# A change to a kernel

A Trainium2 kernel in Tile for eight cores. Each change is traced through the code before it is run; then its result is given, and at the end why.

## The inputs

From the reference program:

~~~python
D_MODEL = 2048
BATCH = 1
SEQ = 256
DEPTH = 1
CHUNK = 64
Q_BLOCK = 128
FOX_HEADS = 8
FOX_HEAD_DIM = 128
DIFF_HEADS = 8
DIFF_QK_DIM = 64
DIFF_HEAD_DIM = 2 * DIFF_QK_DIM
ROPE_DIM = DIFF_QK_DIM // 4
ROPE_THETA = 500000.0
D_FF = 5504
CONV_WIDTH = 3
EPS = 1e-6
NEG_INF = -1e30
FOX_W = FOX_HEADS * FOX_HEAD_DIM
DIFF_W = DIFF_HEADS * DIFF_HEAD_DIM
MIX_W = FOX_W + DIFF_W
IN_COLS = 3 * FOX_W + FOX_HEADS + 3 * DIFF_W
kernel_name = "hybrid_fox_diffattn_convffn"
_drawn_inputs = setup_float32
def setup_float32(seed: int = 0) -> dict:
    key = jax.random.key(0)
    ks = jax.random.split(key, 20)
    f32 = jnp.float32
    nrm = lambda k, shape, s: jax.random.normal(k, shape, f32) * s
    gain = lambda k, shape: 1.0 + 0.02 * jax.random.normal(k, shape, f32)
    return {
        "x": jax.random.normal(ks[0], (BATCH, SEQ, D_MODEL), f32),
        "norm1_g": gain(ks[1], (DEPTH, D_MODEL)),
        "w_in": nrm(ks[2], (DEPTH, D_MODEL, IN_COLS), D_MODEL ** -0.5),
        "b_forget": 3.0 + 0.5 * jax.random.normal(ks[3], (DEPTH, FOX_HEADS), f32),
        "fox_q_g": gain(ks[4], (DEPTH, FOX_HEAD_DIM)),
        "fox_k_g": gain(ks[5], (DEPTH, FOX_HEAD_DIM)),
        "diff_q_g": gain(ks[6], (DEPTH, DIFF_QK_DIM)),
        "diff_k_g": gain(ks[7], (DEPTH, DIFF_QK_DIM)),
        "lam_q1": nrm(ks[8], (DEPTH, DIFF_QK_DIM), 0.1),
        "lam_k1": nrm(ks[9], (DEPTH, DIFF_QK_DIM), 0.1),
        "lam_q2": nrm(ks[10], (DEPTH, DIFF_QK_DIM), 0.1),
        "lam_k2": nrm(ks[11], (DEPTH, DIFF_QK_DIM), 0.1),
        "diff_subln_g": gain(ks[12], (DEPTH, DIFF_HEAD_DIM)),
        "w_out": nrm(ks[13], (DEPTH, MIX_W, D_MODEL), MIX_W ** -0.5),
        "norm2_g": gain(ks[14], (DEPTH, D_MODEL)),
        "w_up": nrm(ks[15], (DEPTH, D_MODEL, 2 * D_FF), D_MODEL ** -0.5),
        "conv_w": nrm(ks[16], (DEPTH, CONV_WIDTH, 2 * D_FF), CONV_WIDTH ** -0.5),
        "conv_b": nrm(ks[17], (DEPTH, 2 * D_FF), 0.02),
        "w_down": nrm(ks[18], (DEPTH, D_FF, D_MODEL), D_FF ** -0.5),
    }
def setup_float32(seed=0):
    import zlib
    import numpy as np
    out = dict(_drawn_inputs(seed))
    spreads = {}
    factors = {'norm1_g': 2.754,
     'fox_q_g': 8.0,
     'fox_k_g': 8.0,
     'diff_q_g': 4.749,
     'diff_k_g': 5.14,
     'lam_k1': 8.0,
     'lam_q2': 8.0,
     'diff_subln_g': 5.8,
     'norm2_g': 4.179,
     'conv_b': 4.385}
    for name, (base, spread) in spreads.items():
        noise = np.random.default_rng([zlib.crc32(name.encode()), seed]).standard_normal(out[name].shape)
        drawn = base * np.exp(spread * noise) if base else spread * noise
        out[name] = __import__('jax').numpy.asarray(drawn.astype(out[name].dtype))
    for name, factor in factors.items():
        out[name] = (out[name] * factor).astype(out[name].dtype)
    return out
def setup_inputs():
    return {k: jnp.asarray(v).astype(jnp.bfloat16) for k, v in setup_float32(0).items()}
~~~

## The kernel

This version passes the check below. Parts that the changes do not touch are left out, as marked.

~~~python
import numpy as np
import ml_dtypes
import concourse.bass as bass
from concourse import mybir
F32 = mybir.dt.float32
BF = mybir.dt.bfloat16
HF = mybir.dt.float16
ALU = mybir.AluOpType
ACTF = mybir.ActivationFunctionType
AX = mybir.AxisListType
ET = mybir.EngineType
GROUP = [list(range(8))]
EPS = 1e-6
S8 = ("core_a", "core_b", "hbm")
def input_shard_spec():
    return {
# ... lines 17 to 22 stand in the diff
    cf = np.zeros((2, 128, NF), np.float32)
    cb = np.zeros((2, 128, 256), np.float32)
    p = np.arange(128)
    inv = 500000.0 ** (-np.arange(0, 16, 2, dtype=np.float32) / np.float32(16))
    for t in range(2):
        fox = 1.0 if t == 0 else 0.0
        nm = np.zeros(128) if t == 0 else ((p % 64) < 16).astype(np.float32)
        cf[t, :, 0] = fox
        cf[t, :, 1] = 1 - fox
        cf[t, :, 2] = fox * 128 ** -0.5
        cf[t, :, 3] = (1 - fox) * 64 ** -0.5
        cf[t, :, 4] = 1.0 if t == 0 else (p < 64)
        cf[t, :, 5] = 0.0 if t == 0 else (p >= 64)
        cf[t, :, 6] = (1 / 128 if t == 0 else 1 / 64) ** 0.5
        cf[t, :, 7] = EPS
        cf[t, :, 8] = nm
        cf[t, :, 9] = 1 - nm
        cf[t, :, 10] = -0.5 * (1 - fox)
        cf[t, :, 11] = 1.0
        for b in range(2):
            ang = (p + 128 * b).astype(np.float32)[:, None] * inv[None, :]
            cf[t, :, 16 + 16 * b : 24 + 16 * b] = np.cos(ang) if t else 1.0
            cf[t, :, 24 + 16 * b : 32 + 16 * b] = np.sin(ang) if t else 0.0
        cf[t, :, 12] = -fox
# ... lines 47 to 50 left out
    return cf, cb.astype(ml_dtypes.bfloat16), np.eye(128, dtype=ml_dtypes.bfloat16), np.eye(128, dtype=np.float16)
def _pb(ap, n):
    return ap[0:1, :].broadcast_to([128, n])
def kernel(tc, ins, outs):
    nc = tc.nc
    V, A, P, T, SP = nc.vector, nc.scalar, nc.gpsimd, nc.tensor, nc.sync
    x, w_in, w_out = ins["x"], ins["w_in"], ins["w_out"]
    w_up, w_down, out = ins["w_up"], ins["w_down"], outs[0]
    cf_np, cb_np, id_np, idh_np = _tables()
    cf_d = nc.inline_tensor(cf_np, name="cfconst")
    cb_d = nc.inline_tensor(cb_np, name="cbconst")
    id_d = nc.inline_tensor(id_np, name="idconst")
    idh_d = nc.inline_tensor(idh_np, name="idhconst")
    def rsq(dst, src, eps, scale=-0.5):
        A.activation(dst, src, ACTF.Ln, bias=eps)
        return A.activation(dst, dst, ACTF.Exp, scale=scale)
    def sync_after(inst, prev):
        tc.add_manual_dep(inst, prev.name, mybir.DependencyInfo(mybir.DependencyClass.Sync, mybir.DependencyReason.DATA), reason="pace")
    with tc.sbuf_pool(name="sb", bufs=1) as sb, tc.tile_pool(name="ps", bufs=2, space=bass.MemoryType.PSUM) as ps:
        def st(shape, dt, name):
# ... lines 71 to 109 stand in the diff
        ldw(8, 8, 2)
        prow = st([1, 640], BF, "prow")
        def ldrow(lst):
            for nm, o, n in lst:
                P.dma_start(out=prow[:, o : o + n], in_=ins[nm][0:1, :])
        ldrow([("fox_q_g", 0, 128), ("fox_k_g", 128, 128), ("diff_q_g", 256, 64), ("diff_k_g", 320, 64)])
        ldrow([("lam_q1", 384, 64), ("lam_k1", 448, 64), ("lam_q2", 512, 64), ("lam_k2", 576, 64)])
        subr = st([128, 1], BF, "subr")
        P.dma_start(out=subr[:], in_=ins["diff_subln_g"][0, :].rearrange("(p o) -> p o", o=1))
# ... lines 119 to 133 stand in the diff
            i = SP.dma_start(out=out_, in_=in_)
# ... lines 135 to 156 stand in the diff
        V.memset(onesb[:], 1.0)
        onef = st([1, 1], F32, "onef")
        V.memset(onef[:], 1.0)
        def warm(n):
# ... lines 161 to 171 stand in the diff
        epe = st([128, 1], F32, "epe")
# ... lines 173 to 179 stand in the diff
        SS = st([128, 2, 2, 16], HF, "SS")
        Gr = st([128, 2, 16], F32, "Gr")
        gsub = st([128, 1], F32, "gsub")
        U = st([128, 128], F32, "U")
        kT = st([128, 2, 256], HF, "kT")
        vS = st([128, 2, 256], HF, "vS")
        lf = st([128, 2, 2], F32, "lf")
        Ms = [st([128, 8, 2, 128], HF, f"M{b}") for b in range(2)]
        Xs = [[st([128, 8, 128], HF, f"X{b}{h}") for h in range(2)] for b in range(2)]
        x1 = [st([128, 2, 128], HF, f"x1{b}") for b in range(2)]
        R2 = [st([128, 128], F32, f"R2{b}") for b in range(2)]
        vb = st([128, 6, 2, 258], BF, "vb")
        cvf = st([128, 4, 11], F32, "cvf")
        wl = st([128, 16, 112], BF, "wl")
        act = [[st([128, 2, 128], BF, f"act{b}{g}") for g in range(3)] for b in range(2)]
        ATw = sb.tile([128, 4, 8, 2, 128], BF, name="ATw", tag="wq")
# ... lines 196 to 230 stand in the diff
            for j in range(2):
                s_f, s_d = (ffs, dds) if j == 0 else (fl, dl)
                V.tensor_scalar(G[:, j].rearrange("p (a b) -> p a b", a=2), pg[:, 256 + 64 * j : 320 + 64 * j].unsqueeze(1).broadcast_to([128, 2, 64]), s_d, None, ALU.mult)
                V.scalar_tensor_tensor(G[:, j], pg[:, 128 * j : 128 * j + 128], s_f, G[:, j], ALU.mult, ALU.add)
            V.tensor_scalar(Gr[:], G[:, :, 0:16], dl, fl, ALU.mult, ALU.add)
            for b in range(2):
                cs = cf[:, 16 + 16 * b : 24 + 16 * b].unsqueeze(1).broadcast_to([128, 2, 8])
                sn = cf[:, 24 + 16 * b : 32 + 16 * b].unsqueeze(1).broadcast_to([128, 2, 8])
                for hh in range(2):
                    P.tensor_tensor(CC[:, b, :, 8 * hh : 8 * hh + 8], Gr[:, :, 8 * hh : 8 * hh + 8], cs, ALU.mult)
                    P.tensor_tensor(SS[:, b, :, 8 * hh : 8 * hh + 8], Gr[:, :, 8 * hh : 8 * hh + 8], sn, ALU.mult)
            P.tensor_copy(out=U[:], in_=cb[:, 128:256])
            P.tensor_scalar(gsub[:], subr[:], 0.8, dl, ALU.mult, ALU.mult)
            P.tensor_scalar(gsub[:], gsub[:], fl, None, ALU.add)
        def gains_col():
            pt = pst([128, 2], F32, "s")
            for j in range(2):
                T.matmul(pt[:, j : j + 1], G[0:1, j], onef[:], start=(j == 0), stop=True, skip_group_check=True)
            V.tensor_scalar(gcol[:, 0:2], pt[:], omc, nmc, ALU.mult, ALU.add)
            V.tensor_scalar(gcol[:, 2:3], gcol[:, 0:1], m0, None, ALU.mult)
            V.tensor_scalar(gcol[:, 3:4], gcol[:, 0:1], m1, None, ALU.mult)
        ls = st([128, 4], F32, "ls")
# ... lines 253 to 259 stand in the diff
            V.tensor_reduce(ls[:, 0:2], lp[:], AX.X, ALU.add)
        def lam_b():
            A.activation(ls[:, 2:4], ls[:, 0:2], ACTF.Exp)
        def lam_c():
            V.scalar_tensor_tensor(nl[:], ls[:, 3:4], -0.2, ls[:, 2:3], ALU.add, ALU.subtract)
            V.tensor_scalar(cco[:, 1:2], nl[:], dl, None, ALU.mult)
        class Blk:
            pass
        B_ = [Blk(), Blk()]
        for b in range(2):
# ... lines 270 to 273 left out
            z.y = st([128, 512], HF, f"y{b}")
            z.t1 = st([128, 2, 4, 16], HF, f"t1{b}")
            z.t2 = st([128, 2, 4, 16], HF, f"t2{b}")
            z.z = st([128, 2], F32, f"z{b}")
            z.za = st([128, 2], F32, f"za{b}")
            z.qm = st([128, 2, 2, 128], HF, f"qm{b}")
            z.pr = st([128, 2, 2, 128 * (b + 1)], HF, f"pr{b}")
            z.mx = st([128, 4], F32, f"mx{b}")
            z.sm = st([128, 4], F32, f"sm{b}")
            z.dg = st([128, 4, 128], HF, f"dg{b}")
            z.aT = st([128, 2, b + 1, 128], HF, f"aT{b}")
            z.so = st([128, 2, 128], BF, f"so{b}")
            z.rs = st([128, 2, 128], F32, f"rs{b}")
            z.mo = st([128, 2, 128], HF, f"mo{b}")
            z.xg = st([128, 2, 128], HF, f"xg{b}")
            z.sx = st([128, 2, 128], BF, f"sx{b}")
            z.srow = st([1, 128], BF, f"srow{b}")
            z.sall = st([1, 8, 128], BF, f"sall{b}")
            z.s = [None, None]
            z.o = [None, None]
            z.xp = [None, None]
        def sqs(b):
            z = B_[b]
            for j in range(2):
                js = slice(256 * j, 256 * j + 256)
                A.activation(z.sq[:, js], qks[b][:, js], ACTF.Square, scale=ssc)
                V.tensor_reduce(z.ss[:, 4 * j : 4 * j + 4], z.sq[:, js].rearrange("p (g d) -> p g d", d=64), AX.X, ALU.add)
            sv, sev = (t[:].rearrange("p (g c) -> p g c", c=2) for t in (z.ss, z.se))
            for c in range(2):
                V.scalar_tensor_tensor(sev[:, :, c], sv[:, :, 1 - c], fl, sv[:, :, c], ALU.mult, ALU.add)
        def ses(b):
            rsq(B_[b].se[:], B_[b].se[:], epr[:, b : b + 1])
        def ynorm(b, part=None):
            z = B_[b]
            if part != 1:
                for j in range(2):
                    js = slice(256 * j, 256 * j + 256)
                    V.tensor_tensor(z.y[:, js].rearrange("p (g d) -> p g d", d=64), qks[b][:, js].rearrange("p (g d) -> p g d", d=64),
                                    z.se[:, 4 * j : 4 * j + 4].unsqueeze(2).broadcast_to([128, 4, 64]), ALU.mult)
            if part != 0:
                yv = z.y[:].rearrange("p (j g d) -> p j g d", j=2, d=64)
                bc = lambda t: t[:, b].unsqueeze(2).broadcast_to([128, 2, 4, 16])
                V.tensor_tensor(z.t1[:], yv[:, :, :, 0:16], bc(CC), ALU.mult)
                V.tensor_tensor(z.t2[:], yv[:, :, :, 0:16], bc(SS), ALU.mult)
                V.tensor_tensor(yv[:, :, :, 0:8], z.t1[:, :, :, 0:8], z.t2[:, :, :, 8:16], ALU.subtract)
                V.tensor_tensor(yv[:, :, :, 8:16], z.t1[:, :, :, 8:16], z.t2[:, :, :, 0:8], ALU.add)
        pvs = [None, None]
        def vp(b, k0, k1):
# ... lines 322 to 335 stand in the diff
            V.scalar_tensor_tensor(z.za[:], z.z[:], -1.0, z.z[:], ALU.mult, ALU.min)
        def za(b):
            z = B_[b]
            A.activation(z.za[:], z.za[:], ACTF.Exp)
            A.activation(z.za[:], z.za[:], ACTF.Ln, bias=one)
        def zf(b):
            z = B_[b]
            V.scalar_tensor_tensor(lf[:, b], z.z[:], 0.0, z.za[:], ALU.min, ALU.subtract)
        def ytr(b):
            z = B_[b]
            z.ptk = pst([128, 2, 128], HF, "t")
            z.ptq = pst([128, 2, 128], HF, "t")
            for i in (2, 3, 0, 1):
                T.transpose((z.ptk if i > 1 else z.ptq)[:, i % 2], z.y[:, i * 128 : (i + 1) * 128], identh[:])
        def qkm(b):
            z = B_[b]
            A.activation(kT[:, :, b * 128 : (b + 1) * 128], z.ptk[:], ACTF.Copy, scale=gcol[:, 1:2])
            V.tensor_scalar(z.qm[:, 0], z.ptq[:], gcol[:, 2:3], None, ALU.mult)
            V.tensor_scalar(z.qm[:, 1], z.ptq[:], gcol[:, 3:4], None, ALU.mult)
        def scores(b, h):
            z = B_[b]
            kn = 128 * (b + 1)
            s = z.s[h] = pst([128, 2, kn], F32, "s")
            T.matmul(s[:, 0, 0:128], lf[:, 0, h : h + 1].broadcast_to([128, 128]), U[:], start=True, stop=False, skip_group_check=True)
            if b:
                T.matmul(s[:, 0, 128:256], lf[:, 0, h : h + 1].broadcast_to([128, 128]), nfx.broadcast_to([128, 128]), start=False, stop=False, skip_group_check=True)
                T.matmul(s[:, 0, 128:256], lf[:, 1, h : h + 1].broadcast_to([128, 128]), U[:], start=False, stop=False, skip_group_check=True)
            for c in range(2):
                T.matmul(s[:, c], z.qm[:, c, h], kT[:, h, 0:kn], start=False, stop=False, skip_group_check=True)
            T.matmul(s[:, :, kn - 128 : kn], ident[:], cb[:, 0:128].unsqueeze(1).broadcast_to([128, 2, 128]), start=False, stop=True, skip_group_check=True)
        def smax(b, h):
            z = B_[b]
            V.tensor_reduce(z.mx[:, 2 * h : 2 * h + 2], z.s[h][:], AX.X, ALU.max, negate=True)
        def sexp(b, h):
            z = B_[b]
            for c in range(2):
                i = 2 * h + c
                A.activation(z.pr[:, h, c], z.s[h][:, c], ACTF.Exp, bias=z.mx[:, i : i + 1], accum_out=z.sm[:, i : i + 1])
        def sdiag(b, h):
            z = B_[b]
            hs = slice(2 * h, 2 * h + 2)
            V.reciprocal(z.sm[:, hs], z.sm[:, hs])
            V.tensor_scalar(z.dg[:, 2 * h], identh[:], z.sm[:, 2 * h : 2 * h + 1], None, ALU.mult)
            V.tensor_scalar(z.dg[:, 2 * h + 1], identh[:], z.sm[:, 2 * h + 1 : 2 * h + 2], cco[:, 1:2], ALU.mult, ALU.mult)
        def pam(b, h):
            z = B_[b]
            z.pa = pst([128, b + 1, 128], F32, "x")
            for kb in range(b + 1):
                for c in range(2):
                    T.matmul(z.pa[:, kb], z.pr[:, h, c, kb * 128 : (kb + 1) * 128], z.dg[:, 2 * h + c], start=(c == 0), stop=(c == 1), skip_group_check=True)
            A.activation(z.aT[:, h], z.pa[:], ACTF.Copy)
        def av(b, h):
            z = B_[b]
            z.o[h] = pst([128, 128], F32, "s")
            for kb in range(b + 1):
                T.matmul(z.o[h][:], vS[:, kb, h * 128 : (h + 1) * 128], z.aT[:, h, kb], start=(kb == 0), stop=(kb == b))
            A.activation(z.so[:, h], z.o[h][:], ACTF.Square, scale=128 ** -0.5)
        def pnm(b, h):
            z = B_[b]
            z.pn = getattr(z, "pn", [None, None])
            z.pn[h] = pst([128, 128], F32, "t")
            T.matmul(z.pn[h][:], onesb[:], z.so[:, h], start=True, stop=True)
            A.activation(z.rs[:, h], z.pn[h][:], ACTF.Ln, bias=epc)
        def pnf(b, h):
            z = B_[b]
            A.activation(z.rs[:, h], z.rs[:, h], ACTF.Exp, scale=mhd)
            V.scalar_tensor_tensor(z.mo[:, h], z.o[h][:], gsub[:], z.rs[:, h], ALU.mult, ALU.mult)
            if h:
                gather(Ms[b], z.mo[:], f"m{b}", "R p h f -> S p R h f")
        def op_half(b, kk, h):
            z = B_[b]
            cs = slice(kk * 128, (kk + 1) * 128)
            if h == 0:
                z.xp[kk] = pst([128, 128], F32, "xs"[kk])
                T.matmul(z.xp[kk][:], xo[:, b, cs], ident[:], start=True, stop=False)
            for r in range(8):
# ... lines 412 to 418 stand in the diff
        def op_sum(b):
            z = B_[b]
            sp_ = pst([1, 128], F32, "t")
            for kk in range(2):
                T.matmul(sp_[:], onesb[:, 0:1], z.sx[:, kk], start=(kk == 0), stop=(kk == 1))
            A.activation(z.srow[:], sp_[:], ACTF.Copy)
            gather(z.sall, z.srow[:], f"s{b}")
        def op_r2(b):
            rp = pst([128, 128], F32, "t")
            for r in range(8):
                T.matmul(rp[:], onesb[0:1, :], B_[b].sall[:, r], start=(r == 0), stop=(r == 7))
            rsq(R2[b][:], rp[:], epc)
        us = {}
        uc = [0]
        def up_mm(b, i, g, j0=0, j1=16):
            key = (b, i)
            if key not in us:
                uc[0] += 1
                us[key] = pst([128, 2, 128], F32, "aav"[uc[0] % 3])
            u = us[key]
            M = 128 if i < 5 else 112
            for j in range(j0, j1):
                k = 2 * (j % 8) + j // 8
                w = wl[:, k] if i == 5 else wu[:, k, 688 * g + i * 128 : 688 * g + i * 128 + 128]
                T.matmul(u[0:M, g], w, Xs[b][j // 8][:, j % 8], start=(j == 0 and g == 0), stop=(j == 15), skip_group_check=True)
        c3s = {}
        def conv(b, i):
            u = us[b, i]
            t0 = 2 + b * 128
            if i < 5:
                V.tensor_tensor(vb[:, i, :, t0 : t0 + 128], u[:], R2[b][:].unsqueeze(1).broadcast_to([128, 2, 128]), ALU.mult)
                parts = [(vb[:, i, g], i + 5 * g, 128) for g in range(2)]
            else:
                V.tensor_tensor(vb[0:112, 5, 0, t0 : t0 + 128], u[0:112, 0], R2[b][0:112], ALU.mult)
                parts = [(vb[0:112, 5, 0], 10, 112)]
            c1s, c2s, c3 = [], [], []
            for src, ci, M in parts:
                c1 = sb.tile([128, 128], F32, name="c1", bufs=4)
                A.activation(c1[0:M], src[:, t0 : t0 + 128], ACTF.Identity, scale=cvf[0:M, 2, ci : ci + 1], bias=cvf[0:M, 3, ci : ci + 1])
                c1s.append(c1)
            flush_mul()
            for (src, ci, M), c1 in zip(parts, c1s):
                c2 = sb.tile([128, 128], F32, name="c2", bufs=4)
                V.scalar_tensor_tensor(c2[0:M], src[:, t0 - 1 : t0 + 127], cvf[0:M, 1, ci : ci + 1], c1[0:M], ALU.mult, ALU.add)
                c2s.append(c2)
            for (src, ci, M), c2 in zip(parts, c2s):
                c = sb.tile([128, 128], BF, name="c3", bufs=16)
                V.scalar_tensor_tensor(c[0:M], src[:, t0 - 2 : t0 + 126], cvf[0:M, 0, ci : ci + 1], c2[0:M], ALU.mult, ALU.add)
                c3.append(c)
            c3s[b, i] = c3
# ... lines 469 to 472 left out
        def glu(b, i, send=False):
            dst = act[b][i // 2][:, i % 2]
            sg = sb.tile([128, 128], BF, name="sg", bufs=4)
            if i < 5:
                cg, cv_ = c3s[b, i]
                A.activation(sg[:], cg[:], ACTF.Silu)
                mul = lambda: V.tensor_tensor(dst, sg[:], cv_[:], ALU.mult)
            else:
                (cg,) = c3s[b, i]
                vl = sb.tile([128, 128], BF, name="vl", bufs=2)
                A.activation(sg[0:48], cg[0:48], ACTF.Silu)
                A.activation(vl[0:48], cg[64:112], ACTF.Copy)
                mul = lambda: V.tensor_tensor(dst[0:48], sg[0:48], vl[0:48], ALU.mult)
            def fin():
                mul()
                if send:
                    send_act(b, i // 2)
            muls.append(fin)
        def send_act(b, g):
            gather(AT[b][g], act[b][g][:], f"a{b}{g}", "R p n f -> S p R n f")
        def down(b, gorder):
            halves = [(0, 256)] if b == 0 else [(0, 128), (128, 256)]
            for hi, (c0, c1) in enumerate(halves):
                d = pst([128, c1 - c0], F32, "s")
                for kk in range(c0 // 128, c1 // 128):
                    T.matmul(d[:, kk * 128 - c0 : (kk + 1) * 128 - c0], x1[b][:, kk], identh[:], start=(kk * 128 == c0), stop=False, skip_group_check=True)
                for gi, g in enumerate(gorder):
                    for n in range(2):
                        i = 2 * g + n
                        K = 128 if i < 5 else 48
                        for r in range(8):
                            T.matmul(d[:], AT[b][g][0:K, r, n], wd[0:K, r, i, c0:c1], start=False, stop=(gi == 2 and n == 1 and r == 7), skip_group_check=True)
                V.tensor_copy(out=fs[b][:, c0:c1], in_=d[:])
# ... lines 506 to 515 stand in the diff
                T.transpose(pt[:, j, 0:11], cvr[:, j], ident[0:11, 0:11])
# ... lines 517 to 685 stand in the diff
def _ins(i):
    return i.ins if hasattr(i, "ins") else i
~~~

## The check

Each version is built for the chip and then run in the instruction-level simulator with its race detector on. The run must end, and the outputs must be finite and agree with the reference within bounds. A version can fail by a data race, a semaphore race, a deadlock, NaN or inf, wrong values, a read of memory that it has not written, or a refusal by the build. The simulator fills memory that was never written with NaN and refuses most reads of bytes that still belong to an earlier tile. Tile gives a tile its slot at its first write; tiles of one tag take their slots in the order in which the code first writes them, while other ready work may be reordered; a deadlock over slots is found when the kernel is built.

## Change 1, to the kernel above

~~~diff
--- before.py
+++ after.py
@@ -17,6 +17,8 @@
         "w_out": (None, None, S8),
         "w_down": (None, None, S8),
         "norm2_g": (None, S8),
+        "norm1_g": (None, S8),
+        "x": (None, None, S8),
     }
 NF = 48
 def _tables():
@@ -71,39 +73,41 @@
             return sb.tile(shape, dt, name=name)
         def pst(shape, dt, tag):
             return ps.tile(shape, dt, tag=tag, name="ps" + tag, bufs={"v": 1, "x": 1}.get(tag, 2))
-        pid = SP.partition_id()
-        ty = pid // 4
-        jj = pid % 4
         ident = st([128, 128], BF, "ident")
         identh = st([128, 128], HF, "identh")
-        g1r = st([16, 128], BF, "g1r")
+        g1r = st([2, 128], BF, "g1r")
         g2r = st([2, 128], BF, "g2r")
+        xo = st([128, 2, 256], BF, "xo")
+        SP.dma_start(out=xo[:], in_=x[0].rearrange("(b p) c -> p b c", p=128))
         A.dma_start(out=ident[:], in_=id_d[:, :])
         A.dma_start(out=g1r[:], in_=ins["norm1_g"][0, :].rearrange("(k p) -> k p", p=128))
-        xs = sb.tile([128, 2, 2048], BF, name="xs", tag="xs")
         wq = sb.tile([128, 16, 512], BF, name="wq", tag="wq")
         wv = st([128, 16, 256], BF, "wv")
         wz = st([128, 16, 2], BF, "wz")
         cf = st([128, NF], F32, "cf")
         cb = st([128, 256], BF, "cb")
+        pid = SP.partition_id()
+        ty = pid // 4
+        jj = pid % 4
         qoff = ty * 3080 + jj * 256
+        goff = pid * 688
+        hold = {}
         def wsl(k0, kn, off, n):
             return w_in[0, k0 * 128 : (k0 + kn) * 128, bass.ds(off, n)].rearrange("(k p) c -> p k c", p=128)
         def ldw(k0, kn, j):
             dst = wq[:, k0 : k0 + kn, 256 * j : 256 * j + 256] if j < 2 else wv[:, k0 : k0 + kn, :]
-            SP.dma_start(out=dst, in_=wsl(k0, kn, qoff + 1024 * j, 256))
-        SP.dma_start(out=xs[:, 0, 0:1024], in_=x[0, 0:128, 0:1024])
-        SP.dma_start(out=xs[:, 0, 1024:2048], in_=x[0, 0:128, 1024:2048])
-        for c in range(4):
+            return SP.dma_start(out=dst, in_=wsl(k0, kn, qoff + 1024 * j, 256))
+        ldw(0, 4, 0)
+        ldw(0, 4, 1)
+        hold["x"] = ldw(4, 4, 0)
+        ldw(4, 4, 1)
+        SP.dma_start(out=cf[:], in_=cf_d[bass.ds(ty, 1), :, :].rearrange("a p f -> (a p) f"))
+        for c in range(2, 4):
             ldw(4 * c, 4, 0)
             ldw(4 * c, 4, 1)
-            if c == 1:
-                SP.dma_start(out=cf[:], in_=cf_d[bass.ds(ty, 1), :, :].rearrange("a p f -> (a p) f"))
         SP.dma_start(out=wz[:], in_=wsl(0, 16, jj * 2 + 3072, 2))
         bfr = st([128, 2], BF, "bfr")
         SP.dma_start(out=bfr[:], in_=_pb(ins["b_forget"][:, bass.ds(jj * 2, 2)], 2))
-        for c in range(2):
-            SP.dma_start(out=xs[:, 1, 1024 * c : 1024 * c + 1024], in_=x[0, 128:256, 1024 * c : 1024 * c + 1024])
         SP.dma_start(out=identh[:], in_=idh_d[:, :])
         ldw(0, 8, 2)
         SP.dma_start(out=cb[:], in_=cb_d[bass.ds(ty, 1), :, :].rearrange("a p f -> (a p) f"))
@@ -119,15 +123,6 @@
         P.dma_start(out=g2r[:], in_=ins["norm2_g"][0, :].rearrange("(k p) -> k p", p=128))
         cvr = st([11, 4, 128], BF, "cvr")
         V.memset(cvr[:], 0.0)
-        goffp = P.partition_id() * 688
-        for g in range(2):
-            o = goffp + 5504 * g
-            P.dma_start(out=cvr[5 * g : 5 * g + 5, 0:3, :], in_=ins["conv_w"][0, :, bass.ds(o, 640)].rearrange("j (i p) -> i j p", p=128))
-            P.dma_start(out=cvr[5 * g : 5 * g + 5, 3, :], in_=ins["conv_b"][0, bass.ds(o, 640)].rearrange("(i p) -> i p", p=128))
-            P.dma_start(out=cvr[10:11, 0:3, 64 * g : 64 * g + 48], in_=ins["conv_w"][0:1, :, bass.ds(o + 640, 48)])
-            P.dma_start(out=cvr[10:11, 3, 64 * g : 64 * g + 48], in_=ins["conv_b"][0:1, bass.ds(o + 640, 48)])
-        xo = st([128, 2, 256], BF, "xo")
-        SP.dma_start(out=xo[:], in_=x[0, :, bass.ds(pid * 256, 256)].rearrange("(b p) c -> p b c", p=128))
         wo = st([128, 16, 256], BF, "wo")
         pace = []
         def paced(out_, in_, depth=3):
@@ -135,22 +130,28 @@
             if len(pace) >= depth:
                 sync_after(_ins(i), _ins(pace[-depth]))
             pace.append(i)
+            return i
         for c in range(4):
             paced(wo[:, 4 * c : 4 * c + 4], w_out[0, 512 * c : 512 * c + 512, :].rearrange("(k p) c -> p k c", p=128))
         wu = st([128, 16, 1376], BF, "wu")
-        goff = pid * 688
         def ldu(c0, c1):
             for g in range(2):
                 for c in range(4):
                     paced(wu[:, 4 * c : 4 * c + 4, 688 * g + c0 : 688 * g + c1],
                           w_up[0, 512 * c : 512 * c + 512, bass.ds(goff + 5504 * g + c0, c1 - c0)].rearrange("(k p) c -> p k c", p=128))
         ldu(0, 256)
+        for g in range(2):
+            o = goff + 5504 * g
+            SP.dma_start(out=cvr[5 * g : 5 * g + 5, 0:3, :], in_=ins["conv_w"][0, :, bass.ds(o, 640)].rearrange("j (i p) -> i j p", p=128))
+            SP.dma_start(out=cvr[5 * g : 5 * g + 5, 3, :], in_=ins["conv_b"][0, bass.ds(o, 640)].rearrange("(i p) -> i p", p=128))
+            SP.dma_start(out=cvr[10:11, 0:3, 64 * g : 64 * g + 48], in_=ins["conv_w"][0:1, :, bass.ds(o + 640, 48)])
+            SP.dma_start(out=cvr[10:11, 3, 64 * g : 64 * g + 48], in_=ins["conv_b"][0:1, bass.ds(o + 640, 48)])
         ldu(256, 512)
         ldu(512, 688)
         wd = st([128, 8, 6, 256], BF, "wd")
         for r in range(8):
-            paced(wd[:, r, 0:5], w_down[0, r * 688 : r * 688 + 640, :].rearrange("(k p) c -> p k c", p=128))
-        paced(wd[0:48, :, 5, :], w_down[0].rearrange("(r q) c -> q r c", q=688)[640:688])
+            paced(wd[:, r, 0:5], w_down[0, r * 688 : r * 688 + 640, :].rearrange("(k p) c -> p k c", p=128), 2)
+        paced(wd[0:48, :, 5, :], w_down[0].rearrange("(r q) c -> q r c", q=688)[640:688], 2)
         A.preload_act_table_set("natural_log_exp_and_others")
         fl, dl, ffs, dds, m0, m1, ssc, epc, nmc, omc, mhd, one, nfx = (cf[:, i : i + 1] for i in range(13))
         onesb = st([128, 128], BF, "onesb")
@@ -161,11 +162,12 @@
             w = pst([128, 512], F32, "v")
             for _ in range(n):
                 T.matmul(w[:, 0:256], wrm[:, 0:128], wrm[:], start=True, stop=True)
-        gt = st([128, 18], F32, "gt")
+        gt = st([128, 4], F32, "gt")
         wrm = st([128, 256], BF, "wrm")
         V.memset(wrm[:], 0.0)
-        junk = st([128, 2048], BF, "junk")
-        ssp = st([128, 2, 4], F32, "ssp")
+        junk = st([128, 256], BF, "junk")
+        ssp = st([128, 2], F32, "ssp")
+        sxa = st([128, 8, 2], F32, "sxa")
         ssx = st([128, 2], F32, "ssx")
         r1 = st([128, 2], F32, "r1")
         epr = st([128, 2], F32, "epr")
@@ -173,7 +175,8 @@
         V.memset(epe[:], EPS)
         cco = st([128, 2], F32, "cco")
         V.memset(cco[:], 1.0)
-        xT = st([128, 16, 256], HF, "xT")
+        xTb = [st([128, 8, 2, 128], HF, f"xT{b}") for b in range(2)]
+        xTo = [st([128, 2, 128], HF, f"xTo{b}") for b in range(2)]
         G = st([128, 2, 128], F32, "G")
         gcol = st([128, 4], F32, "gcol")
         CC = st([128, 2, 2, 16], HF, "CC")
@@ -196,35 +199,36 @@
         ATx = [st([128, 8, 2, 128], BF, f"ATx{g}") for g in range(2)]
         AT = [[ATw[:, g] for g in range(3)], [ATw[:, 3], ATx[0][:], ATx[1][:]]]
         fs = [st([128, 256], BF, f"fs{b}") for b in range(2)]
-        fax = sb.tile([128, 2, 2048], BF, name="fax", tag="xs")
+        fax = st([128, 2, 2048], BF, "fax")
         P.memset(vb[:, :, :, 0:2], 0.0)
         P.memset(wl[:, :, 48:64], 0.0)
         for b in range(2):
             P.memset(act[b][2][:], 0.0)
-        xpt = {}
-        def xpose(b, c):
-            xpt[b, c] = pst([128, 4, 128], BF, "s" if b and c < 2 else "t")
-            for k in range(4):
-                T.transpose(xpt[b, c][:, k], xs[:, b, (4 * c + k) * 128 : (4 * c + k + 1) * 128], ident[:])
-        def xcopy(b, p, eng):
-            src = xpt[b, p // 2][:, 2 * (p % 2) : 2 * (p % 2) + 2]
-            ts = slice(b * 128, b * 128 + 128)
-            if eng == "V":
-                V.tensor_tensor(xT[:, 2 * p : 2 * p + 2, ts], src, gt[:, 2 * p : 2 * p + 2].unsqueeze(2).broadcast_to([128, 2, 128]), ALU.mult)
-            else:
-                for k in range(2):
-                    A.activation(xT[:, 2 * p + k, ts], src[:, k], ACTF.Copy, scale=gt[:, 2 * p + k : 2 * p + k + 1])
-        def ssq(b, c, n):
-            w = 2048 // n
-            A.activation(junk[:, c * w : (c + 1) * w], xs[:, b, c * w : (c + 1) * w], ACTF.Square, scale=2048 ** -0.5, accum_out=ssp[:, b, c : c + 1])
-        def ssqfin(b, n):
-            V.tensor_reduce(ssx[:, b : b + 1], ssp[:, b, 0:n], AX.X, ALU.add)
-            rsq(r1[:, b : b + 1], ssx[:, b : b + 1], epe[:])
-            V.tensor_scalar(epr[:, b : b + 1], ssx[:, b : b + 1], EPS, EPS, ALU.add, ALU.mult)
+        def gather(dst, src, stream, pat="R p f -> S p R f"):
+            with tc.collective(replica_groups=GROUP, shared_outs=[dst[:]], sems=1, stream=stream) as cc:
+                inc = cc.remote_dma_broadcast_einops(dst[:], src, remote_sem=cc.sems[0], repeat=pat)
+                cc.wait_inc(cc.sems[0], inc, acquire=[dst[:]])
+        def xown(b):
+            pt = pst([128, 2, 128], BF, "t")
+            for k in range(2):
+                T.transpose(pt[:, k], xo[:, b, k * 128 : (k + 1) * 128], ident[:])
+            i = V.tensor_tensor(xTo[b][:], pt[:], gt[:, 0:2].unsqueeze(2).broadcast_to([128, 2, 128]), ALU.mult)
+            gather(xTb[b], xTo[b][:], f"xt{b}", "R p h f -> S p R h f")
+            return i
+        def ssq():
+            for b in range(2):
+                A.activation(junk[:], xo[:, b], ACTF.Square, scale=2048 ** -0.5, accum_out=ssp[:, b : b + 1])
+            gather(sxa, ssp[:], "ssx")
+        def ssqfin():
+            V.tensor_reduce(ssx[:], sxa[:].rearrange("p r b -> p b r"), AX.X, ALU.add)
+            rsq(r1[:], ssx[:], epe[:])
+            V.tensor_scalar(epr[:], ssx[:], EPS, EPS, ALU.add, ALU.mult)
+        def xT(b, k):
+            return xTb[b][:, k // 2, k % 2]
         qks = [pst([128, 512], F32, "a") for _ in range(2)]
         def qkp(b, k0, k1):
             for k in range(k0, k1):
-                T.matmul(qks[b][:], xT[:, k, b * 128 : (b + 1) * 128], wq[:, k], start=(k == 0), stop=(k == 15))
+                T.matmul(qks[b][:], xT(b, k), wq[:, k], start=(k == 0), stop=(k == 15))
         def gains():
             pg = pst([128, 384], F32, "s")
             T.matmul(pg[:], onesb[0:1, :], prow[:, 0:384], start=True, stop=True)
@@ -253,7 +257,7 @@
         lp = st([128, 2, 64], F32, "lp")
         nl = st([128, 1], F32, "nl")
         def lam_a():
-            pl = pst([128, 4, 64], F32, "x")
+            pl = pst([128, 4, 64], F32, "s")
             T.matmul(pl[:], onesb[0:1, :], prow[:, 384:640].rearrange("p (a b) -> p a b", a=4), start=True, stop=True)
             V.tensor_copy(out=lp[:], in_=pl[:, 0:4:2])
             V.tensor_tensor(lp[:], lp[:], pl[:, 1:4:2], ALU.mult)
@@ -322,14 +326,14 @@
             if k0 == 0:
                 pvs[b] = pst([128, 256], F32, "v")
             for k in range(k0, k1):
-                T.matmul(pvs[b][:], xT[:, k, b * 128 : (b + 1) * 128], wv[:, k], start=(k == 0), stop=(k == 15))
+                T.matmul(pvs[b][:], xT(b, k), wv[:, k], start=(k == 0), stop=(k == 15))
         def vcopy(b):
             A.activation(vS[:, b], pvs[b][:], ACTF.Copy, scale=r1[:, b : b + 1])
         def zp(b):
             z = B_[b]
-            z.pz = pst([128, 2], F32, "xv"[b])
+            z.pz = pst([128, 2], F32, "x")
             for k in range(16):
-                T.matmul(z.pz[:], xT[:, k, b * 128 : (b + 1) * 128], wz[:, k], start=(k == 0), stop=(k == 15))
+                T.matmul(z.pz[:], xT(b, k), wz[:, k], start=(k == 0), stop=(k == 15))
         def zv(b):
             z = B_[b]
             V.scalar_tensor_tensor(z.z[:], z.pz[:], r1[:, b : b + 1], bfr[:], ALU.mult, ALU.add)
@@ -412,7 +416,7 @@
                 T.matmul(z.xp[kk][:], wo[:, 2 * r + h, cs], Ms[b][:, r, h], start=False, stop=(h == 1 and r == 7))
         def op_send(b, kk):
             z = B_[b]
-            V.tensor_scalar(z.xg[:, kk], z.xp[kk][:], gt[:, 16 + kk : 17 + kk], None, ALU.mult)
+            V.tensor_scalar(z.xg[:, kk], z.xp[kk][:], gt[:, 2 + kk : 3 + kk], None, ALU.mult)
             gather(Xs[b][kk], z.xg[:, kk], f"x{b}{kk}")
             A.activation(z.sx[:, kk], z.xp[kk][:], ACTF.Square, scale=2048 ** -0.5)
             A.activation(x1[b][:, kk], z.xp[kk][:], ACTF.Copy)
@@ -506,10 +510,6 @@
                 fa = fax[:, b].rearrange("p (r f) -> p r f", r=8)
                 gather(fa[:, :, c0:c1], fs[b][:, c0:c1], f"f{b}{hi}")
             SP.dma_start(out=out[0, b * 128 : (b + 1) * 128, :], in_=fax[:, b])
-        def gather(dst, src, stream, pat="R p f -> S p R f"):
-            with tc.collective(replica_groups=GROUP, shared_outs=[dst[:]], sems=1, stream=stream) as cc:
-                inc = cc.remote_dma_broadcast_einops(dst[:], src, remote_sem=cc.sems[0], repeat=pat)
-                cc.wait_inc(cc.sems[0], inc, acquire=[dst[:]])
         def prep_conv():
             pt = pst([128, 4, 12], BF, "t")
             for j in range(4):
@@ -517,169 +517,131 @@
             V.tensor_copy(out=cvf[:], in_=pt[:, :, 0:11])
         def prep_wl():
             V.tensor_copy(out=wl[:, :, 0:48], in_=wu[:, :, 640:688])
-            A.activation(wl[:, :, 64:112], wu[:, :, 1328:1376], ACTF.Copy)
+            V.tensor_copy(out=wl[:, :, 64:112], in_=wu[:, :, 1328:1376])
         with tc.manual_schedule(engines={ET.PE, ET.Activation, ET.DVE}):
-            warm(12)
-            pt = pst([128, 16], BF, "t")
-            T.transpose(pt[:], g1r[:], ident[0:16, 0:16])
-            V.tensor_copy(out=gt[:, 0:16], in_=pt[:])
-            ssq(0, 0, 2)
-            ssq(0, 1, 2)
-            for c in range(2):
-                xpose(0, c)
-                xcopy(0, 2 * c, "V")
-                xcopy(0, 2 * c + 1, "V")
-            warm(6)
+            warm(8)
+            pt = pst([128, 2], BF, "t")
+            T.transpose(pt[:], g1r[:], ident[0:2, 0:2])
+            V.tensor_copy(out=gt[:, 0:2], in_=pt[:])
+            i = xown(0)
+            sync_after(_ins(hold["x"]), _ins(i))
+            xown(1)
+            ssq()
+            warm(10)
             qkp(0, 0, 4)
-            for c in range(2, 4):
-                xpose(0, c)
-                xcopy(0, 2 * c, "V")
-                xcopy(0, 2 * c + 1, "V")
-            warm(4)
+            qkp(1, 0, 4)
             qkp(0, 4, 8)
-            ssqfin(0, 2)
+            ssqfin()
             gains()
-            warm(4)
+            qkp(1, 4, 8)
             qkp(0, 8, 12)
-            warm(2)
+            qkp(1, 8, 12)
             qkp(0, 12, 16)
             sqs(0)
             zp(0)
             gains_col()
+            lam_a()
             ses(0)
-            xpose(1, 0)
-            xpose(1, 1)
+            qkp(1, 12, 16)
             ynorm(0, 0)
             zv(0)
             za(0)
             ynorm(0, 1)
             zf(0)
-            xcopy(1, 0, "V")
-            xcopy(1, 2, "A")
-            xcopy(1, 3, "A")
+            sqs(1)
             warm(8)
             ytr(0)
-            xcopy(1, 1, "V")
             qkm(0)
-            ssq(1, 0, 4)
-            warm(8)
+            zp(1)
+            warm(6)
             scores(0, 0)
             scores(0, 1)
-            lam_a()
-            xpose(1, 2)
-            xpose(1, 3)
+            ses(1)
+            smax(0, 0)
+            sexp(0, 0)
             vp(0, 0, 16)
-            smax(0, 0)
+            zv(1)
+            smax(0, 1)
             lam_b()
-            smax(0, 1)
-            sexp(0, 0)
+            sexp(0, 1)
             lam_c()
-            sexp(0, 1)
-            xcopy(1, 4, "V")
+            ynorm(1, 0)
             vcopy(0)
             sdiag(0, 0)
             pam(0, 0)
-            qkp(1, 0, 2)
             sdiag(0, 1)
-            xcopy(1, 5, "V")
-            xcopy(1, 6, "V")
-            xcopy(1, 7, "V")
+            vp(1, 0, 4)
             pam(0, 1)
             av(0, 0)
-            qkp(1, 2, 3)
             av(0, 1)
+            ynorm(1, 1)
+            vp(1, 4, 8)
             pnm(0, 0)
-            qkp(1, 3, 4)
             pnm(0, 1)
             pnf(0, 0)
             pnf(0, 1)
-            qkp(1, 4, 8)
             pt = pst([128, 2], BF, "t")
             T.transpose(pt[:], g2r[:], ident[0:2, 0:2])
-            V.tensor_copy(out=gt[:, 16:18], in_=pt[:])
-            for c in range(1, 4):
-                ssq(1, c, 4)
-            ssqfin(1, 4)
-            qkp(1, 8, 16)
-            sqs(1)
-            zp(1)
-            zv(1)
-            ses(1)
+            V.tensor_copy(out=gt[:, 2:4], in_=pt[:])
             za(1)
+            zf(1)
+            vp(1, 8, 16)
+            ytr(1)
+            qkm(1)
+            vcopy(1)
+            scores(1, 0)
+            scores(1, 1)
+            smax(1, 0)
+            sexp(1, 0)
+            smax(1, 1)
+            sdiag(1, 0)
             op_half(0, 0, 0)
-            op_half(0, 1, 0)
             op_half(0, 0, 1)
             op_send(0, 0)
-            ynorm(1, 0)
+            op_half(0, 1, 0)
             op_half(0, 1, 1)
             op_send(0, 1)
-            ynorm(1, 1)
-            zf(1)
-            vp(1, 0, 4)
+            sexp(1, 1)
+            pam(1, 0)
             op_sum(0)
-            vp(1, 4, 16)
-            vcopy(1)
-            ytr(1)
-            up_mm(0, 0, 0, 0, 8)
-            qkm(1)
-            up_mm(0, 0, 1, 0, 8)
-            scores(1, 0)
-            smax(1, 0)
-            sexp(1, 0)
-            scores(1, 1)
-            smax(1, 1)
+            sdiag(1, 1)
+            pam(1, 1)
             prep_conv()
-            sdiag(1, 0)
-            up_mm(0, 0, 0, 8, 16)
-            sexp(1, 1)
-            op_r2(0)
-            up_mm(0, 0, 1, 8, 16)
-            sdiag(1, 1)
-            pam(1, 0)
-            up_mm(0, 1, 0)
-            conv(0, 0)
-            pam(1, 1)
-            up_mm(0, 1, 1, 0, 8)
             av(1, 0)
             av(1, 1)
-            up_mm(0, 1, 1, 8, 16)
             pnm(1, 0)
             pnm(1, 1)
             pnf(1, 0)
             pnf(1, 1)
-            conv(0, 1)
-            up_mm(0, 2, 0)
-            up_mm(0, 2, 1)
-            conv(0, 2)
-            up_mm(0, 3, 0)
-            up_mm(0, 3, 1)
+            up_mm(0, 0, 0)
+            op_r2(0)
+            up_mm(0, 0, 1)
+            conv(0, 0)
             op_half(1, 0, 0)
             op_half(1, 0, 1)
             op_send(1, 0)
             op_half(1, 1, 0)
             op_half(1, 1, 1)
             op_send(1, 1)
-            conv(0, 3)
-            prep_wl()
-            up_mm(0, 4, 0)
+            up_mm(0, 1, 0)
             op_sum(1)
-            up_mm(0, 4, 1)
-            conv(0, 4)
-            up_mm(0, 5, 0)
+            up_mm(0, 1, 1)
+            conv(0, 1)
+            up_mm(1, 0, 0)
             op_r2(1)
-            conv(0, 5)
-            up_mm(1, 0, 0)
             up_mm(1, 0, 1)
-            for i in range(6):
-                glu(0, i, i % 2 == 1)
+            glu(0, 0)
+            glu(0, 1, True)
             conv(1, 0)
             glu(1, 0)
-            for i in (1, 2, 3, 5, 4):
-                up_mm(1, i, 0)
+            for b, i in ((1, 1), (0, 2), (0, 3), (1, 2), (1, 3), (0, 5), (0, 4), (1, 5), (1, 4)):
+                up_mm(b, i, 0)
                 if i < 5:
-                    up_mm(1, i, 1)
-                conv(1, i)
-                glu(1, i, i in (1, 3, 4))
+                    up_mm(b, i, 1)
+                conv(b, i)
+                glu(b, i, i in (1, 3, 4))
+                if (b, i) == (1, 2):
+                    prep_wl()
             flush_mul()
             down(0, [0, 1, 2])
             down(1, [0, 1, 2])
~~~

### Trace

1. The diff in order.
- `input_shard_spec`: `norm1_g` and `x` become column shards.
- Preamble: `g1r` [2,128]; `xo` loaded first; `xs` gone; `pid`, `goff` earlier; `ldw` returns its DMA, one kept in `hold["x"]`.
- `cvr` loads move from the Pool queue to SP; `paced` returns its DMA, depth 2 for `wd`.
- `gt` [128,4], `junk` [128,256], `ssp` [128,2], new `sxa`, `xTb`, `xTo`; `fax` gets its own storage.
- `gather` moves up; `xown`, `ssq`, `ssqfin` replace `xpose`, `xcopy` and the old sums.
- `pl` goes to tag "s", both `pz` to "x"; `op_send` reads `gt` columns 2 and 3; `prep_wl` uses only VectorE.
- The manual schedule is rewritten, with a dependency on `hold["x"]`.

2. Shapes of the shards. `x` is [1,256,256] per core, so `x[0].rearrange("(b p) c -> p b c", p=128)` is [128,2,256], the shape of `xo`. `norm1_g` has 256 values per core, and `(k p)` gives 2 rows for `g1r`. The old `xo` took columns `pid * 256`, and `wo` is already the S8 column shard, so shard number and `pid` must agree for the passing kernel. The residual operand is unchanged.

3. Does the gathered layout give the right contraction chunk? Core r holds chunks 2r and 2r+1 and writes `xTo[b][:, h]`. The pattern "R p h f -> S p R h f" puts it in `xTb[b][:, r, h]`. `xT(b, k)` reads `[:, k // 2, k % 2]`: k=0 is (0,0), k=7 is (3,1), k=15 is (7,1). These meet `wq[:, k]`, `wv[:, k]` and `wz[:, k]` on chunk k. The gain is `gt[:, 0:2]`, the core's own two chunks. The values match the old ones.

4. RMS sums. Each `Square` has scale 2048^-0.5 and sums 256 columns into `ssp[:, b]`, and the two columns are distinct. The gather fills `sxa` [128,8,2]; the view `p r b -> p b r` is reduced over r to `ssx` [128,2]. Eight partial means add up to the whole mean. `r1` and `epr` are then written for both b before `zv`, `ses` or `vcopy`. `junk` is overwritten by the same engine and never read.

5. Can `sync_after(_ins(hold["x"]), _ins(i))` close a cycle? It makes `ldw(4, 4, 0)` on SP wait for the VectorE multiply of `xown(0)`. That multiply needs `pt`, hence `xo` (SP, issued before the held load) and `ident` (ACT queue), and `gt`, hence `g1r` (ACT queue). Ahead of it on VectorE stand memsets and the `gt` copy; none reads an SP load. On PE, `warm(8)` needs only `wrm`. `cf`, behind the held load, is first used in `gains`. The edge points to an instruction traced later, but nothing that instruction needs leads back to the held load. First qkp use of the held bytes is `qkp(0, 4, 8)`, after the multiply in the code. No cycle results.

6. `cvr` on SP: `V.memset(cvr[:], 0.0)` precedes the loads and is a tracked write, so the DMAs follow it. `goff` is an SP value used on SP. The largest end is 4816 + 5504 + 640 + 48 = 11008, the width of `conv_w`. `prep_conv` reads `cvr` through a tracked dependency.

7. Tag "t", two slots: `gt` pt, `xown(0)`, `xown(1)`, `ptk0`, `ptq0`, `pnm(0,0)`, `pnm(0,1)`, `g2r` pt, `ptk1`, `ptq1`, `op_sum(0)`, `prep_conv`, `pnm(1,0)`, `pnm(1,1)`, `op_r2(0)`, `op_sum(1)`, `op_r2(1)`. Each reuses the slot two places before. For example `g2r` pt needs the Ln of `pnm(0, 0)`, and `op_sum(0)` needs `qkm(1)`'s read of `ptk`; both precede in code. No entry waits for a later one.

8. Tag "s": pg, gains_col, pl, scores 00, 01, o00, o01, scores 10, 11, xp[1] of b=0, o10, o11, xp[1] of b=1, then `down`. Suspicion: does o10, the first tile of `av(1, 0)`, wait on a late reader of scores 11? Its readers are `smax(1, 1)` and `sexp(1, 1)`, both before `av(1, 0)`. xp[1] of b=0 replaces scores 10, whose `sexp(1, 0)` is earlier; o10 and o11 replace scores 11 and xp[1] of b=0, in either order, the latter read in `op_send(0, 1)`. Scores 10 replaces o00, read by `pnf(0, 0)`. All close.

9. Tag "x", one slot: pz0, pz1, pa00, pa01, xp[0] b=0, pa10, pa11, xp[0] b=1. pz1 waits for `zv(0)`, before `zp(1)`; pa00 waits for `zv(1)`, before `pam(0, 0)`; pa10 waits for `op_send(0, 0)`, also before. Tag "v": warm tiles, pvs0, pvs1 after `vcopy(0)`, then `us` (0,1) after `vcopy(1)`, (0,2), (1,3), (1,5), each after the earlier conv.

10. Tag "a" from `"aav"[uc % 3]`: qks0, qks1, then (0,0), (1,0), (1,1), (0,3), (1,2), (0,5), (0,4), (1,4). (1,1) needs `conv(0, 0)`; (0,3) needs `conv(1, 0)`; (1,4) needs `conv(0, 5)`. All stand earlier. `qkp` of both b alternate in different banks, so one start does not clear the other's bits, consistent with the Trainium skill's PSUM page, which ties a clear to the bank written.

11. Convolution edges: `conv(1, i)` reads columns 128 and 129 of `vb`, written by `conv(0, i)`. In the loop (0,2), (0,3), (0,5), (0,4) each precede their b=1 partner; i=0 and 1 did so before. `prep_wl` runs after (1,2), ahead of (0,5), and its two VectorE writes miss columns 48:64 of the memset. Group 2 is sent at i=4, after i=5's multiply was queued; `flush_mul()` ends the list.

12. Lifetimes and space. `ATw` still takes the `wq` slot; its first gather is queued at `glu(0, 1, True)`, after the last `qkp`. `fax` no longer depends on `xs`. `xs` (8 KiB) makes way for `fax` (8 KiB), `xTb` replaces `xT` at 8 KiB, `xTo` adds 1 KiB and `junk` drops 3.5 KiB, so the total falls.

13. New gathers use separate streams "xt0", "xt1", "ssx" and separate destinations, with `wait_inc` acquiring each. Sources are `xTo` and `ssp` tiles never rewritten. VectorE legality: `xown` has one PSUM input and an SBUF `gt`.

14. Weighing. The riskiest new access is the held load with its edge to a later instruction; step 5 closes it, since `xo`, `ident` and `g1r` arrive without it. Slot orders close and the values agree. The forecast is a pass, with residual doubt over the builder's handling of that forward edge and the 8-byte gather.

Verdict before the run: it passes the check (chance of passing: 77 in 100).

### Result

The version passed the check.

## Why change 1 passed

A near version deadlocked:

~~~text
concourse.bass_interp.DeadlockException: Deadlock detected!
Tile psv_488 (needed by I-489, InstMatmult from kernel.py::164) is waiting for a slot of tag 'v' of pool 'ps' (bufs=1); all of that tag's slots are held by psv_471.
If the tiles on a line above must be live at the same time, raise bufs= for their tag or give some of them another tag.
Core 0, ins I-490, InstMatmult from kernel.py::164 deadlocked waiting for instruction I-489, InstMatmult from kernel.py::164 to start in instruction I-490
Core 0, ins I-491, InstMatmult from kernel.py::164 deadlocked waiting for instruction I-490, InstMatmult from kernel.py::164 to start in instruction I-491
[cut]
~~~

From that version to this one:

~~~diff
--- before.py
+++ after.py
@@ -258,5 +258,5 @@
         nl = st([128, 1], F32, "nl")
         def lam_a():
-            pl = pst([128, 4, 64], F32, "x")
+            pl = pst([128, 4, 64], F32, "s")
             T.matmul(pl[:], onesb[0:1, :], prow[:, 384:640].rearrange("p (a b) -> p a b", a=4), start=True, stop=True)
             V.tensor_copy(out=lp[:], in_=pl[:, 0:4:2])
@@ -332,5 +332,5 @@
         def zp(b):
             z = B_[b]
-            z.pz = pst([128, 2], F32, "xv"[b])
+            z.pz = pst([128, 2], F32, "x")
             for k in range(16):
                 T.matmul(z.pz[:], xT(b, k), wz[:, k], start=(k == 0), stop=(k == 15))
@@ -541,4 +541,5 @@
             zp(0)
             gains_col()
+            lam_a()
             ses(0)
             qkp(1, 12, 16)
@@ -559,6 +560,6 @@
             smax(0, 0)
             sexp(0, 0)
-            lam_a()
             vp(0, 0, 16)
+            zv(1)
             smax(0, 1)
             lam_b()
@@ -569,5 +570,4 @@
             sdiag(0, 0)
             pam(0, 0)
-            zv(1)
             sdiag(0, 1)
             vp(1, 0, 4)
~~~

The place most likely to break was the single slot of PSUM tag "v": `bufs={"v": 1, "x": 1}` in the code. The new schedule puts `warm(6)` straight after `zp(1)`, and each `warm` opens a "v" tile. The line that keeps this safe is `z.pz = pst([128, 2], F32, "x")`.

The near version had `"xv"[b]`, so block 1's tile took "v". The message fits: psv_471, sixteen matmuls in `zp(1)`, then psv_488, whose first write is I-489, the matmul of `warm`. Its reader `zv(1)` had to release the slot, but stood after `pam(0, 0)`. On VectorE that lies behind `smax(0, 0)`, which needs `scores(0, 0)`, which lies behind `warm(6)` on TensorE. That is a cycle. The message reports the wait for a slot that another tile holds; that the holder keeps it until its reader has run is how Tile releases a slot.

Now block 1's tile waits in "x" only for `zv(0)`, placed before `zp(1)`, and `warm(6)` follows an earlier `warm` in "v". `zv(1)` moved ahead of `smax(0, 1)`, so "x" is free before `pam(0, 0)`. The move alone, with "v" kept, would still leave `zv(1)` behind `smax(0, 0)` (not run). The kernel before the change also used "v", but ran `zv(1)` straight after `zp(1)`, with no `warm` between.

On a chip. No chip run of this version is shown, and a pass in the simulator leaves that open.

The trace in hindsight. The forecast was right, and step 9 decided it. It lists pz0 and pz1 in "x", with `zv(0)` before `zp(1)` and `zv(1)` before `pam(0, 0)`, and leaves only warm tiles ahead of pvs0 in "v". The recounted slot orders of steps 7 to 10 and the sizes of step 12 hold. Step 1 is wrong on one point: only `goff` moves earlier, while `pid = SP.partition_id()` moves later, below the loads of `xo`, `ident` and `g1r`. It still stands before its first use in `ty`, so the forecast does not depend on it. 

Step 14 ranked the held load first; the near run shows the slot order was the tighter place. The pass settles both open doubts for this build: the edge to a later instruction and the 8-byte gather. Step 2 rested on an inference that shard number and `pid` agree, which the pass supports.

To carry over. When a reordered manual schedule places another tile of a one-slot PSUM tag between a tile's writer and its reader, check that the reader does not stand, on its own engine, behind work that needs the blocked engine.
